# A change to a kernel

A Trainium2 kernel in Tile. Each change is traced through the code before it is run; then its result is given, and at the end why.

## The inputs

From the reference program:

~~~python
D_MODEL = 1024
BATCH = 1
SEQ = 1024
DEPTH = 1
DEC_BATCH = 1
DEC_SEQ = 256
PAST_LEN = 128
DN_HEADS = 4
DN_DK = 128
DN_DV = 128
DN_QK = DN_HEADS * DN_DK
DN_V = DN_HEADS * DN_DV
DN_CHUNK = 64
CONV_K = 5
DN_CONV_CH = 2 * DN_QK + DN_V
SG_GROUPS = 4
SG_GROUP_DIM = 128
SG_WIDTH = SG_GROUPS * SG_GROUP_DIM
SG_CHUNK = 128
N_MEM = 256
XA_HEADS = 4
XA_HEAD_DIM = D_MODEL // XA_HEADS
D_FF = ((8 * D_MODEL + 3 * 256 - 1) // (3 * 256)) * 256
N_IN = DN_CONV_CH + 4 * DN_HEADS + DN_V + 2 * SG_WIDTH + 2 * D_MODEL
EPS = 1e-6
kernel_name = 'hybrid_deltanet_gmlp_memxattn_encoder'
_drawn_inputs = setup_inputs
def setup_inputs(seed: int = 0) -> dict:
    key = jax.random.key(seed)
    ks = iter(jax.random.split(key, 48))
    f32 = jnp.float32
    nrm = lambda shape, fan: jax.random.normal(next(ks), shape, f32) * (fan ** -0.5)
    gain = lambda shape: 1.0 + 0.02 * jax.random.normal(next(ks), shape, f32)
    small = lambda shape: 0.02 * jax.random.normal(next(ks), shape, f32)
    nl = DEPTH
    a_log = jnp.log(jax.random.uniform(next(ks), (nl, 2, DN_HEADS), f32, 1.0, 16.0))
    dt = jnp.exp(jax.random.uniform(next(ks), (nl, 2, DN_HEADS), f32, np.log(1e-3), np.log(1e-1)))
    dt_bias = dt + jnp.log(-jnp.expm1(-dt))
    return {
        'x_prompt': jax.random.normal(next(ks), (BATCH, SEQ, D_MODEL), f32),
        'x_sample': jax.random.normal(next(ks), (DEC_BATCH, DEC_SEQ, D_MODEL), f32),
        'mem_prompt': jax.random.normal(next(ks), (BATCH, N_MEM, D_MODEL), f32),
        'mem_sample': jax.random.normal(next(ks), (DEC_BATCH, N_MEM, D_MODEL), f32),
        'norm_mix_w': gain((nl, D_MODEL)),
        'w_in': nrm((nl, D_MODEL, N_IN), D_MODEL),
        'conv_w': nrm((nl, CONV_K, DN_CONV_CH), CONV_K),
        'dn_a_log': a_log,
        'dn_dt_bias': dt_bias,
        'dn_norm_w': gain((nl, DN_DV)),
        'w_up_a': nrm((nl, DN_V, D_MODEL), DN_V),
        'sg_ln_w': gain((nl, SG_WIDTH)),
        'sg_ln_b': small((nl, SG_WIDTH)),
        'sg_w': nrm((nl, SG_GROUPS, SG_CHUNK, SG_CHUNK), SG_CHUNK),
        'sg_b': small((nl, SG_GROUPS, SG_CHUNK)),
        'w_up_b': nrm((nl, SG_WIDTH, D_MODEL), SG_WIDTH),
        'w_out': nrm((nl, D_MODEL, D_MODEL), D_MODEL),
        'norm_xa_w': gain((nl, D_MODEL)),
        'norm_mem_w': gain((nl, D_MODEL)),
        'xa_w_q': nrm((nl, D_MODEL, D_MODEL), D_MODEL),
        'xa_w_kv': nrm((nl, D_MODEL, 2 * D_MODEL), D_MODEL),
        'xa_w_o': nrm((nl, D_MODEL, D_MODEL), D_MODEL),
        'norm_ffn_w': gain((nl, D_MODEL)),
        'ffn_w_gate_up': nrm((nl, D_MODEL, 2 * D_FF), D_MODEL),
        'ffn_w_down': nrm((nl, D_FF, D_MODEL), D_FF),
        'final_norm_w': gain((D_MODEL,)),
    }
def setup_inputs(seed=0):
    import zlib
    import numpy as np
    out = dict(_drawn_inputs(seed))
    spreads = {}
    factors = {'norm_mix_w': 3.59,
     'dn_norm_w': 7.843,
     'sg_ln_w': 7.599,
     'sg_ln_b': 8.0,
     'sg_b': 8.0,
     'norm_xa_w': 8.0,
     'norm_mem_w': 8.0,
     'norm_ffn_w': 15.284,
     'final_norm_w': 7.883}
    for name, (base, spread) in spreads.items():
        noise = np.random.default_rng([zlib.crc32(name.encode()), seed]).standard_normal(out[name].shape)
        drawn = base * np.exp(spread * noise) if base else spread * noise
        out[name] = __import__('jax').numpy.asarray(drawn.astype(out[name].dtype))
    for name, factor in factors.items():
        out[name] = (out[name] * factor).astype(out[name].dtype)
    return out
~~~

## The kernel

This version passes the check below. Parts that the changes do not touch are left out, as marked.

~~~python
import math
from contextlib import ExitStack
import concourse.bass as bass
import concourse.tile as tile
from concourse import mybir
from concourse._compat import with_exitstack
F32 = mybir.dt.float32
F32R = mybir.dt.float32r
I32 = mybir.dt.int32
AF = mybir.ActivationFunctionType
ALU = mybir.AluOpType
AX = mybir.AxisListType
PSUM = bass.MemoryType.PSUM
DRAM = bass.MemoryType.DRAM
P = 128
D = 1024
KT = D // P
NP, NS = 1024, 256
NTOK = NP + NS
NCH = NTOK // P
NMEM = 256
HEADS = 4
NFF = 2816 // P
EPS = 1e-6
BLOCKS = ((0, 512), (512, 512), (1024, 256))
PAIRS = NFF // 2
GELU_C = 0.044715
GELU_S = math.sqrt(2.0 / math.pi)
C_ID, C_TRI, C_NEG, C_M64, C_M128, C_BD, C_ONE = 0, 128, 384, 640, 768, 896, 900
N_CONST = 901
S_MIX, S_XA, S_MEM, S_FFN, S_FIN, S_CONV, S_DNW, S_LNW, S_LNB = 0, 8, 16, 24, 32, 40, 100, 101, 105
N_SMALL = 109
def f32(ap):
    return ap.bitcast(F32)
# ... lines 35 to 39 left out
class Trunk:
    def __init__(self, ctx, tc, a):
# ... lines 42 to 45 left out
        self.order, self.taken, self.split_done, self.loaded = [], 0, 0, 0
        self.raws, self.tiles = {}, {}
# ... lines 48 to 58 left out
    def main(self, gen):
        for _ in gen:
            self.pump()
    def side(self, gen):
        s = Side(gen, self.clock)
        self.sides.append(s)
        return s
    def finish(self, *which):
        while any(s in self.sides for s in which):
            self.clock = max(self.clock, min(s.at for s in self.sides))
            self.pump()
    def until(self, s, ready):
        while not ready():
            self.clock = max(self.clock, s.at)
            self.pump()
    def mm(self, out, l, r, start=True, stop=True, more=False):
        n = 1
        for x in out.shape[1:]:
            n *= x
        if l.dtype == F32R:
            self.clock += max(n, 16) / 2.4 * (1 if n >= 256 else 4)
        else:
            self.clock += (4 * n / 2.4) if n > 1 else 2
        self.nc.tensor.matmul(out, l, r, start=start, stop=stop, skip_group_check=more)
    def mm3(self, ps, pairs, start=True, stop=True, more=False):
        last = len(pairs) - 1
        for i, (wh, wl, xh, xl) in enumerate(pairs):
            self.mm(ps, wh, xh, start and i == 0, False, more)
            self.mm(ps, wh, xl, False, False, more)
            self.mm(ps, wl, xh, False, stop and i == last, more)
            yield 0
    def tr(self, out, x, ident):
        self.clock += 64
        self.nc.tensor.transpose(out, x, ident)
    def split(self, hi, lo, src, eng=None):
        self.nc.scalar.activation(hi, src, AF.Copy)
        (eng or self.nc.vector).tensor_tensor(out=lo, in0=src, in1=f32(hi), op=ALU.subtract)
    def raw(self):
        return self.wp.tile([P, 1056], F32, tag="raw", name="raw")
    def load(self, i):
        while self.loaded <= i and self.loaded < len(self.order):
            src = self.order[self.loaded][0]
            raw = self.raw()[:, :1024]
            self.nc.sync.dma_start(raw, src)
            self.raws[self.loaded] = raw
            self.loaded += 1
    def split_w(self, i):
        while self.split_done <= i and self.split_done < len(self.order):
            j = self.split_done
            self.load(j)
            key = self.order[j][1]
            p = getattr(self, key)
            hi = p.tile([P, 1024], F32R, tag="whi", name="whi")
            lo = p.tile([P, 1024], F32R, tag="wlo", name="wlo")
            self.split(hi, lo, self.raws.pop(j), self.nc.vector if self.lo_vector else self.nc.gpsimd)
            self.tiles[j] = (hi, lo)
            self.split_done += 1
    def take(self):
        i = self.taken
        self.taken += 1
        self.split_w(i)
        self.load(i + 1)
        return self.tiles.pop(i)
    def ahead(self):
        self.split_w(self.taken)
        self.load(self.taken + 1)
@with_exitstack
def trunk_kernel(ctx: ExitStack, tc: tile.TileContext, a):
    nc = tc.nc
    V, S, G, T, SY = nc.vector, nc.scalar, nc.gpsimd, nc.tensor, nc.sync
    K = Trunk(ctx, tc, a)
    mm, mm3, tr, split = K.mm, K.mm3, K.tr, K.split
    def pool(name, bufs=1, **kw):
        if kw.get("space") != DRAM:
            kw["reuse_waits"] = "tile"
        return tc.tile_pool(name=name, bufs=bufs, **kw)
    cp = ctx.enter_context(pool("const"))
    wp = K.wp = ctx.enter_context(pool("w", 2))
    hp = ctx.enter_context(pool("h"))
    pm = ctx.enter_context(pool("pm", 4, space=PSUM))
    pq = ctx.enter_context(pool("pq", 4, space=PSUM))
    dp = ctx.enter_context(pool("dram", space=DRAM))
    ctx.enter_context(tc.manual_schedule(engines={nc.tensor.engine}))
    fills = [16, 17, 18, 19] + list(range(16))
    plan = []
    n = 0
    for h in range(HEADS):
        for kind in range(3):
            plan.append(("conv", kind, h))
# ... lines 148 to 154 stand in the diff
        elif job[0] == "gate":
            order.append((a["w_g"][job[1]], "wp"))
    order += [(a["w_k"][m], "wp") for m in range(KT)]
    order += [(a["w_v"][h, i], "wp") for h in range(HEADS) for i in range(2)]
    order += [(a["w_ub"][m], "wp") for m in range(KT // 2)]
    order += [(a["w_ua"][m], "wp") for m in range(KT // 2)]
    order += [(a["w_out"][m], "wp" if m < 2 else "wx") for m in range(KT)]
    order += [(a["w_q"][m], "wp") for m in range(KT)]
    order += [(a["w_o"][m], "wp" if m < 2 else "wx") for m in range(KT)]
    K.order = order
    cst = cp.tile([P, N_CONST], F32, name="cst")
    sm = cp.tile([P, N_SMALL], F32, name="sm")
    ident = cst[:, C_ID : C_ID + P]
# ... lines 168 to 171 left out
    one = cst[:, C_ONE : C_ONE + 1]
    def bank(p=pq, tag="b"):
        return p.tile([P, 512], F32, tag=tag, name="bank")
    def wk(w, k, m=P):
        return w[0][:, k * m : (k + 1) * m], w[1][:, k * m : (k + 1) * m]
    def rsqrt(y, x, scratch):
        V.tensor_scalar(out=y.bitcast(I32), in0=x.bitcast(I32), scalar1=-0.5, scalar2=float(0x5F3759DF), op0=ALU.mult, op1=ALU.add)
        for _ in range(3):
            V.scalar_tensor_tensor(out=scratch, in0=y, scalar=-0.5, in1=x, op0=ALU.mult, op1=ALU.mult)
            V.tensor_tensor(out=scratch, in0=scratch, in1=y, op=ALU.mult)
            V.scalar_tensor_tensor(out=y, in0=scratch, scalar=1.5, in1=y, op0=ALU.add, op1=ALU.mult)
    class Norm:
        def __init__(self, p, n):
            self.p, self.n = p, n
            self.acc = p.tile([P, 512], F32, tag="nacc", name="nacc", bufs=2)[:, :n]
            self.k = 0
        def add(self, x, eng=None):
            if self.k == 0:
                S.activation(self.acc, x, AF.Square)
            else:
                sq = self.p.tile([P, 512], F32, tag="nsq", name="nsq", bufs=3)[:, : self.n]
                S.activation(sq, x, AF.Square)
                (eng or V).tensor_tensor(out=self.acc, in0=self.acc, in1=sq, op=ALU.add)
            self.k += 1
        def rest(self, xk, wcol, sink, pace=1300, shared=(), lag=1500, ks=range(KT), inplace=False, ready=None, halves=1, lag2=2800):
            p, n = self.p, self.n
            nb = n // P
            yield lag
            pc = bank()
            for c in range(nb):
                for i in range(halves):
                    mm(pc[:, c : c + 1], self.acc[:, i * n + c * P : i * n + (c + 1) * P], one, i == 0, i == halves - 1)
            y = p.tile([P, 4], F32, tag="nst", name="nst", bufs=2)[:, :nb]
            ms, sc = pc[:, 4 : 4 + nb], pc[:, 8 : 8 + nb]
            V.tensor_scalar(out=ms, in0=pc[:, :nb], scalar1=1.0 / D, scalar2=EPS, op0=ALU.mult, op1=ALU.add)
            rsqrt(y, ms, sc)
            yield lag2
            pb = bank()
            for c in range(nb):
                mm(pb[:, c * P : (c + 1) * P], y[:, c : c + 1].to_broadcast([P, P]), ident)
            while ready is not None and not ready():
                yield 300
            if shared:
                rb = self.acc
                S.activation(rb, pb[:, :n], AF.Copy)
            for k in ks:
                if k in shared:
                    S.activation(xk(k), xk(k), AF.Copy, scale=sm[:, wcol + k : wcol + k + 1])
                    G.tensor_tensor(out=xk(k), in0=xk(k), in1=rb, op=ALU.mult)
                    sink(k, xk(k))
                    continue
                t = xk(k) if shared or inplace else p.tile([P, 512], F32, tag="nsq", name="nt", bufs=3)[:, :n]
                V.scalar_tensor_tensor(out=t, in0=xk(k), scalar=sm[:, wcol + k : wcol + k + 1], in1=pb[:, :n], op0=ALU.mult, op1=ALU.mult)
                sink(k, t)
                yield pace * n / 512
    def norm(p, xk, n, wcol, sink, pace=1300, step=700, lag=1500):
        nm = Norm(p, n)
        for k in range(KT):
            nm.add(xk(k))
            yield step
        yield from nm.rest(xk, wcol, sink, pace, lag=lag)
    def to_h(h, b):
        return lambda k, t: split(h[b][0][:, k, :], h[b][1][:, k, :], t, V if k % 2 else G)
    def act_tiles(p=None):
        p = p or hp
        return [
            (
                p.tile([P, KT, n], F32R, tag=f"hi{b}", name=f"hi{b}"),
                p.tile([P, KT, n], F32R, tag=f"lo{b}", name=f"lo{b}"),
            )
            for b, (_, n) in enumerate(BLOCKS)
        ]
    def proj(ps, w, h, b, ks=range(KT)):
        if (id(h), b) in K.pending:
            K.finish(K.pending.pop((id(h), b)))
        hi, lo = h[b]
        yield from mm3(ps, [(*wk(w, k), hi[:, k, :], lo[:, k, :]) for k in ks], ks[0] == 0, ks[-1] == KT - 1)
    def tile_of(h, evac):
        w = K.take()
        for b, (t0, n) in enumerate(BLOCKS):
            ps = bank(pm)[:, :n]
            yield from proj(ps, w, h, b)
            if b == 0:
                K.ahead()
# ... lines 256 to 259 left out
    ses = ExitStack()
    svp = ses.enter_context(pool("svw", 2))
    xp = ses.enter_context(pool("xin"))
    sv = []
    def x_load(src, t0, n, name):
        x = xp.tile([P, KT, 512], F32, tag="x", name=name)[:, :, :n]
        for k in range(0, KT, 2):
            SY.dma_start(x[:, k : k + 2, :], src[:, k : k + 2, t0 : t0 + n])
        return x
    def sv_raw(half):
        raws = [K.raw() for _ in range(2)]
# ... lines 271 to 314 stand in the diff
    gtd = dp.tile([16, P, NTOK], F32, name="gtd")
    tbd = dp.tile([KT, P, NTOK], F32, name="tbd")
    grd = dp.tile([2, 40, P], F32, name="grd")
    sqd = dp.tile([3, HEADS, P, NS], F32, name="sqd")
    beta = cp.tile([P, 2, 40], F32, name="beta")
    gcol = cp.tile([P, 2, 40], F32, name="gcol")
# ... lines 321 to 337 stand in the diff
    sw = sp.tile([P, 4, P], F32, name="sw")
# ... lines 339 to 345 stand in the diff
        V.tensor_scalar(out=mu[:, cs], in0=mu[:, cs], scalar1=1.0 / 512, scalar2=None, op0=ALU.mult)
# ... lines 347 to 353 stand in the diff
            V.tensor_scalar(out=vg[:, c, :], in0=vg[:, c, :], scalar1=mu[:, c : c + 1], scalar2=rs[:, c : c + 1], op0=ALU.subtract, op1=ALU.mult)
    lns = {}
    def decays():
        S.activation(rows[:, 0:8], rows[:, 0:8], AF.Exp)
        wk5 = sp.tile([P, 5, NCH, 8], F32, name="wk5")
        z, s_, q_, p_, r_ = (wk5[:, i] for i in range(5))
        gm = sp.tile([P, 2, 40], F32, name="gm")
        def cols(dst, d):
            return (
                (dst[:, d, 0:32].rearrange("p (h c) -> p c h", h=4), slice(0, 8)),
                (dst[:, d, 32:40].rearrange("p (h c) -> p c h", h=4), slice(8, 10)),
            )
        S.activation(z, ab[:, :, 0:8], AF.Tanh, scale=0.5)
        for d in range(2):
            for dst, cc in cols(beta, d):
                V.tensor_scalar(out=dst, in0=z[:, cc, 4 * d : 4 * d + 4], scalar1=0.5, scalar2=0.5, op0=ALU.mult, op1=ALU.add)
        V.tensor_tensor(out=r_, in0=ab[:, :, 8:16], in1=rows[:, 8:16].unsqueeze(1).to_broadcast([P, NCH, 8]), op=ALU.add)
        V.scalar_tensor_tensor(out=z, in0=r_, scalar=-1.0, in1=r_, op0=ALU.mult, op1=ALU.max)
        S.activation(z, z, AF.Exp, scale=-1.0)
        yield 1500
        V.tensor_scalar(out=s_, in0=z, scalar1=2.0, scalar2=None, op0=ALU.add)
        V.reciprocal(s_, s_)
        V.tensor_tensor(out=s_, in0=s_, in1=z, op=ALU.mult)
        V.tensor_tensor(out=q_, in0=s_, in1=s_, op=ALU.mult)
        V.tensor_scalar(out=p_, in0=q_, scalar1=1.0 / 17, scalar2=None, op0=ALU.mult)
        for j in (15, 13, 11, 9, 7, 5, 3):
            V.scalar_tensor_tensor(out=p_, in0=p_, scalar=1.0 / j, in1=q_, op0=ALU.add, op1=ALU.mult)
        V.scalar_tensor_tensor(out=p_, in0=p_, scalar=1.0, in1=s_, op0=ALU.add, op1=ALU.mult)
        V.tensor_scalar(out=r_, in0=r_, scalar1=0.0, scalar2=None, op0=ALU.max)
        V.scalar_tensor_tensor(out=p_, in0=p_, scalar=2.0, in1=r_, op0=ALU.mult, op1=ALU.add)
        for d in range(2):
            for dst, cc in cols(gm, d):
                n = cc.stop - cc.start
                V.scalar_tensor_tensor(
                    out=dst, in0=p_[:, cc, 4 * d : 4 * d + 4], scalar=-1.0,
                    in1=rows[:, 4 * d : 4 * d + 4].unsqueeze(1).to_broadcast([P, n, 4]), op0=ALU.mult, op1=ALU.mult)
        gr = sp.tile([40, 2, P], F32, name="gr")
        yield 9000
        pr = bank()
        for d in range(2):
            mm(pr[:40, d * P : (d + 1) * P], gm[:, d, :], tri[d])
        V.tensor_copy(gr, pr[:40, : 2 * P].rearrange("p (d t) -> p d t", d=2))
        SY.dma_start(grd.rearrange("d r t -> r d t"), gr)
        yield 1000
        pt = bank()
# ... lines 399 to 427 stand in the diff
        mm(pw, one.to_broadcast([P, P]), sw.rearrange("p g t -> p (g t)"))
        for g in range(4):
            V.scalar_tensor_tensor(out=bias2[:, g, :], in0=pw[:, g * P : (g + 1) * P], scalar=lnb05[:, g : g + 1], in1=bias2[:, g, :], op0=ALU.mult, op1=ALU.add)
    def mix(g, b, ug):
        t0, n = BLOCKS[b]
        while lns[b] in K.sides:
            yield 300
        yield MIX
        pmx = bank()
        for c in range(n // P):
            mm(pmx[:, c * P : (c + 1) * P], vg[:, t0 // P + c, g * P : (g + 1) * P], sw[:, g, :])
        mx = sp.tile([P, 512], F32, tag="gt", name="mx", bufs=3)[:, :n]
        V.scalar_tensor_tensor(
            out=quad(mx), in0=quad(pmx[:, :n]),
# ... lines 442 to 472 stand in the diff
    des = ExitStack()
    qp = des.enter_context(pool("dn"))
    mine = qp.tile([P, 4], F32, name="mine")
    for i, (x, y) in enumerate(((0, 2), (1, 3), (0, 1), (2, 3))):
        V.scalar_tensor_tensor(out=mine[:, i : i + 1], in0=bdm[:, x : x + 1], scalar=-1.0, in1=bdm[:, y : y + 1], op0=ALU.mult, op1=ALU.subtract)
    def gs():
        return qp.tile([P, 514], F32, tag="gs", name="gs", bufs=3)
    def conv_tile(kind, h, out):
        w = K.take()
        acc = qp.tile([P, NP], F32, tag=f"cv{kind}", name="acc", bufs=1 if kind == 2 else 2)
        wc = S_CONV + 5 * (kind * 4 + h)
        def conv(raw, dst, n):
            for j in range(5):
                wj = sm[:, wc + j : wc + j + 1]
                src = raw[:, j : j + n]
                if j == 0:
                    S.activation(dst, src, AF.Copy, scale=wj)
# ... lines 490 to 493 left out
            S.activation(t, dst, AF.Tanh, scale=0.5)
            yield CONV
            V.scalar_tensor_tensor(out=dst, in0=t, scalar=1.0, in1=dst, op0=ALU.add, op1=ALU.mult)
        def after():
            for b, n in ((0, 510), (1, 514)):
                while len(raws) <= b:
                    yield 300
                yield from conv(raws[b], acc[:, 510 * b : 510 * b + n], n)
            out.append(quad(acc))
            while len(raws) < 3:
                yield 300
            smp = gs()[:, :NS]
            yield from conv(raws[2], smp, NS)
            SY.dma_start(sqd[kind, h], smp)
        def new_raw(*zeros):
            raw = qp.tile([P, 518], F32, tag="craw", name="craw", bufs=3)
            for x in zeros:
                G.memset(raw[:, x : x + 2], 0.0)
            return raw
        raws = []
        K.side(after())
        for b, (t0, n) in enumerate(BLOCKS):
            ps = bank(pm)[:, :n]
            yield from proj(ps, w, x_h, b)
            if b == 0:
                K.ahead()
                first, second = new_raw(0), new_raw(516)
                S.activation(first[:, 2 : 2 + n], ps, AF.Copy)
                G.tensor_copy(second[:, 0:4], first[:, 510:514])
                raws.append(first)
            elif b == 1:
                S.activation(second[:, 4 : 4 + n], ps, AF.Copy)
                raws.append(second)
            else:
                raw = new_raw(0, 258)
                S.activation(raw[:, 2 : 2 + n], ps, AF.Copy)
                raws.append(raw)
# ... lines 531 to 533 left out
    def big(tag, bufs=1):
        return qp.tile([P, 8, P], F32, tag=tag, name=tag, bufs=bufs)
# ... lines 536 to 539 left out
    def dn_batch(bi, qkv, chains):
        cs = slice(8 * bi, 8 * bi + 8)
        cw = qp.tile([P, 20, 8], F32, tag="cw", name="cw", bufs=2)
# ... lines 543 to 548 left out
        for d in range(2):
            gb = big(f"gb{d}")
            SY.dma_start(gb, grd[d, cs, :].unsqueeze(0).to_broadcast([P, 8, P]))
            dec.append(gb)
        yield 2500
        for d in range(2):
            gb = dec[d]
            gc = gcol[:, d, cs]
# ... lines 557 to 560 left out
            V.tensor_tensor(out=bpe_, in0=gl, in1=gc, op=ALU.subtract)
            S.activation(bpe_, bpe_, AF.Exp)
            S.activation(eg_, gc, AF.Exp)
            for c in range(8):
                V.scalar_tensor_tensor(out=gb[:, c, :], in0=gb[:, c, :], scalar=gc[:, c : c + 1], in1=neg[d], op0=ALU.subtract, op1=ALU.add)
# ... lines 566 to 569 left out
            bp.append(bp_), bpe.append(bpe_), egl.append(egl_), eg.append(eg_), neg_eg.append(ne_)
        ssk, ssq, r, scr, r2, iv = (cw[:, i] for i in (0, 1, 2, 3, 6, 7))
        pg = [bank(pm), bank(pm)]
        for b in range(8):
            mm(pg[b // 4][:, (b % 4) * P : (b % 4 + 1) * P], k2[:, b, :], k2[:, b, :])
        junk = gs()[:, :P]
        for b in range(8):
            V.scalar_tensor_tensor(
                out=junk, in0=pg[b // 4][:, (b % 4) * P : (b % 4 + 1) * P], scalar=1.0, in1=ident, op0=ALU.mult, op1=ALU.mult,
# ... lines 579 to 581 left out
        V.tensor_scalar(out=scr, in0=ssk, scalar1=4.0 * EPS, scalar2=None, op0=ALU.add)
        rsqrt(r, scr, r2)
        V.tensor_tensor(out=r2, in0=r, in1=r, op=ALU.mult)
        V.scalar_tensor_tensor(out=iv, in0=r, scalar=0.5, in1=scr, op0=ALU.mult, op1=ALU.mult)
        for d in range(2):
            V.tensor_tensor(out=bp[d], in0=beta[:, d, cs], in1=r2, op=ALU.mult)
            V.tensor_tensor(out=bpe[d], in0=bpe[d], in1=bp[d], op=ALU.mult)
        aT = [big(f"aT{d}", 2) for d in range(2)]
        for hf in range(2):
            hs = slice(4 * hf, 4 * hf + 4)
            pa = bank()
            for c in range(4):
                mm(pa[:, c * P : (c + 1) * P], k2[:, 4 * hf + c, :], q2[:, 4 * hf + c, :])
# ... lines 595 to 606 left out
        for d in range(2):
            for s in range(4):
                q = slice(32 * s, 32 * s + 32)
# ... lines 610 to 620 left out
        for i in range(30, -1, -1):
# ... lines 622 to 624 left out
            V.tensor_tensor(
                out=t3, in0=u3[:, i:, c:].rearrange("p j c -> p c j"),
                in1=XL[:, 32 * i + i : 32 * i + 32].unsqueeze(1).to_broadcast([P, m, n]), op=ALU.mult)
# ... lines 628 to 654 left out
        pc = bank()
# ... lines 656 to 662 left out
        V.tensor_scalar(out=ssq, in0=pc[:, :8], scalar1=4.0 * EPS, scalar2=EPS * P, op0=ALU.add, op1=ALU.mult)
        V.tensor_tensor(out=X[0], in0=X[0], in1=X[1], op=ALU.add)
# ... lines 665 to 700 left out
        halves = [slice(4 * hf, 4 * hf + 4) for hf in range(2)]
# ... lines 702 to 746 left out
        for step in range(nsteps):
            last = step == nsteps - 1
            for grp in groups:
                ws = {}
# ... lines 751 to 802 left out
        sso, ms, t_ = cw[:, 4], cw[:, 5], cw[:, 19]
# ... lines 804 to 807 left out
        V.scalar_tensor_tensor(out=ms, in0=sso, scalar=1.0 / P, in1=ssq, op0=ALU.mult, op1=ALU.add)
        rsqrt(t_, ms, sso)
        yield ROOT[bi]
        V.tensor_tensor(out=o, in0=o, in1=t_.unsqueeze(2).to_broadcast([P, 8, P]), op=ALU.mult)
# ... lines 812 to 825 left out
        S.activation(t, ps, AF.Tanh, scale=0.5)
# ... lines 827 to 831 left out
    def gate_pair(i, j):
        ws = [K.take()]
# ... lines 834 to 845 left out
            t = qp.tile([P, NP], F32, tag=f"cv{kind}", name="acc", bufs=1 if kind == 2 else 2)
# ... lines 847 to 849 left out
    def sample():
# ... lines 851 to 871 left out
        raw = qp.tile([P, 518], F32, tag="craw", name="mraw", bufs=3)[:, :512]
# ... lines 873 to 876 left out
    mhi = hp.tile([P, KT, 512], F32R, tag="hi0", name="mhi")
    mlo = hp.tile([P, KT, 512], F32R, tag="lo0", name="mlo")
# ... lines 879 to 891 left out
    def load_yb():
        for b, (t0, n) in enumerate(BLOCKS):
            hi, lo = yb_h[b]
# ... lines 895 to 899 left out
    def mem_k(m):
        w = K.take()
        ps = bank(pm)
        for k in range(KT):
            wh, wl = wk(w, k)
# ... lines 905 to 913 left out
    def mem_v(h):
        pss = [bank(pm)[:, :256] for _ in range(4)]
        for i in range(2):
            w = K.take()
            for c in range(4):
                cs = slice(c * P, (c + 1) * P)
                for k in range(4):
                    wh, wl = wk(w, k, 256)
# ... lines 922 to 942 left out
    def up_b():
        gate_load()
        for j, (m, b) in enumerate(jobs):
# ... lines 946 to 949 left out
            hi, lo = yb_h[b]
# ... lines 951 to 958 left out
    def load_ya():
        des.close()
        up = K.up = ues.enter_context(pool("up"))
        for b, (t0, n) in enumerate(BLOCKS):
            hi, lo = (up.tile([P, 4, n], F32R, tag=f"{x}{b}", name=f"y{x}{b}") for x in ("hi", "lo"))
# ... lines 964 to 971 left out
        def finish(b, k, t):
            hi, lo = y_h[b]
            V.tensor_tensor(out=t[0], in0=t[0], in1=t[1], op=ALU.mult)
            split(hi[:, k : k + 2, :], lo[:, k : k + 2, :], t[0], V)
        todo = [(b, k) for b in range(3) for k in (0, 2)]
# ... lines 977 to 984 left out
    def rest():
        for m in range(1, KT):
            yield from mem_k(m)
        for h in range(HEADS):
            yield from mem_v(h)
        yield from up_b()
# ... lines 991 to 1006 left out
            ta, tb = (up.tile([P, 512], F32, tag=f"g{x}", name=f"g{x}", bufs=6)[:, :n] for x in "ab")
# ... lines 1008 to 1010 left out
    def up_a():
        for _ in range(3):
            merge_load()
        for j, (m, b) in enumerate(jobs):
# ... lines 1015 to 1018 left out
            hi, lo = y_h[b]
# ... lines 1020 to 1027 left out
    K.lo_vector = False
# ... lines 1029 to 1035 left out
        def parts(self, m, b, ks, ps=None):
# ... lines 1037 to 1046 left out
        def run(self, xsrc, scale, wcol, xpool, store, sinks=None, then=None, ready=None, after=None):
# ... lines 1048 to 1095 left out
    K.wx = wxs.enter_context(pool("wx", 6))
# ... lines 1097 to 1103 left out
    def attend(h, qh, ql, kh, kl, vh, vl, o_h):
        es = {}
        def scores(b, c):
# ... lines 1107 to 1111 left out
            for j in range(2):
                ms = slice(j * 512 + g * NMEM, j * 512 + (g + 1) * NMEM)
# ... lines 1114 to 1130 left out
        todo = [(b, c) for b, (_, n) in enumerate(BLOCKS) for c in range(0, n // P, 2)]
        yield some(todo)
        yield some(todo)
        for b, (t0, n) in enumerate(BLOCKS):
# ... lines 1135 to 1143 left out
            for j in range(2):
# ... lines 1145 to 1155 left out
                else:
                    hi, lo = o_h[b]
# ... lines 1158 to 1161 left out
    for h in range(HEADS):
# ... lines 1163 to 1183 left out
        if h == HEADS - 1:
            o_h = act_tiles()
            raws = []
# ... lines 1187 to 1195 left out
            for b in range(3):
                hi, lo = o_h[b]
                for i in range(3):
                    sl = slice(2 * i, 2 * i + 2)
# ... lines 1200 to 1214 left out
    def sinks(b, x, hs):
        hi, lo = hs[b]
# ... lines 1217 to 1228 left out
    def pair_of(p):
        return tuple(p.tile([P, 1024], F32R, tag=tag, name=tag, bufs=2) for tag in ("whi", "wlo"))
# ... lines 1231 to 1234 left out
    def gu_sa(f):
# ... lines 1236 to 1238 left out
        hi, lo = gu_w[f, 1] = pair_of(wp)
        s = sum_room()
        G.tensor_tensor(out=s[:, 512:], in0=u[:, :512], in1=u[:, 512:], op=ALU.add)
        G.tensor_tensor(out=s[:, :512], in0=s[:, 512:], in1=g[:, :512], op=ALU.add)
# ... lines 1243 to 1248 left out
        G.tensor_tensor(out=s[:, :512], in0=g[:, :512], in1=u[:, :512], op=ALU.add)
        G.tensor_tensor(out=s[:, 512:], in0=gu_w[f, "s2"], in1=g[:, 512:], op=ALU.add)
# ... lines 1251 to 1267 left out
    K.wx = tpool
    r2, t3 = ((Two(), Two()) for _ in range(2))
    def room_of():
        return tuple(tpool.tile([P, 1024], F32R, tag=t, name=t) for t in ("whi", "wlo"))
# ... lines 1272 to 1280 left out
    x0, x1 = room, _ = op.x[:2]
    half = lambda hl, i: tuple(t[:, 4 * i : 4 * i + 4, :] for t in hl)
# ... lines 1283 to 1287 left out
    def combinations():
        normed = K.pending[id(h3), 1]
        while normed in K.sides:
# ... lines 1291 to 1325 left out
    def copied(ps, t=None):
# ... lines 1327 to 1337 left out
        S.activation(t, src, AF.Tanh, scale=0.5)
        V.scalar_tensor_tensor(out=t, in0=t, scalar=1.0, in1=src, op0=ALU.add, op1=ALU.mult)
        return t
    def gate_of(ps, p):
        V.tensor_tensor(out=p, in0=p, in1=ps, op=ALU.add)
# ... lines 1343 to 1345 left out
        V.scalar_tensor_tensor(out=out, in0=u, scalar=sign, in1=t, op0=ALU.mult, op1=ALU.mult)
# ... lines 1347 to 1360 left out
        V.scalar_tensor_tensor(out=r, in0=r, scalar=-1.0, in1=t2, op0=ALU.mult, op1=ALU.subtract)
        SY.dma_start(gq[3, p], r)
        V.tensor_tensor(out=b12, in0=t2, in1=b12, op=ALU.subtract)
        SY.dma_start(gq[4, p], b12)
        t4_ = ff(x2p, "nsq", "t", bufs=3) if f == NFF - 1 else t1
        V.scalar_tensor_tensor(out=t4_, in0=r, scalar=-1.0, in1=t1, op0=ALU.mult, op1=ALU.subtract)
# ... lines 1367 to 1382 left out
        ps = bundles[i]
# ... lines 1384 to 1390 left out
    def b_split(j):
        if j >= 7 * len(bundles):
            return
        ps = bundles[j % len(bundles)]
        t = hp.tile([P, 2, 4, 512], F32R, tag="lo0" if j % 2 else "hi0", name="bhl")
        n = ps.stop - ps.start
        raw = b_raw.pop(j)
        for x in ([0, 1] if n == 3 else [0, 2]):
            sl = slice(x, x + 1 if n == 3 and x == 0 else x + 2)
# ... lines 1400 to 1436 left out
    def sample(ps, w, ks):
# ... lines 1438 to 1440 left out
    def ff_plain():
# ... lines 1442 to 1446 left out
        def first(wg, wu, f):
# ... lines 1448 to 1472 left out
        smp.extend(half(h3[2], i) for i in range(2))
# ... lines 1474 to 1484 left out
    def ff_up(f):
# ... lines 1486 to 1488 left out
        pa, pb = bank(pm), bank(pm)
# ... lines 1490 to 1515 left out
        V.tensor_tensor(out=c22, in0=c22, in1=pe, op=ALU.add)
# ... lines 1517 to 1543 left out
    wa, wb = w_tile(hp, "hi1"), w_tile(hp, "lo1")
# ... lines 1545 to 1550 left out
    def w_load(e, half, us):
        t, k = home[e][us[0]]
        lo, hi = units[us[0]].start, units[us[-1]].stop
# ... lines 1554 to 1557 left out
    def a_prep(i):
# ... lines 1559 to 1572 left out
        elif ph == 4:
            src = p(0, 0)
            V.tensor_tensor(out=src, in0=p(0, 1), in1=p(1, 1), op=ALU.subtract)
        elif ph == 5:
# ... lines 1577 to 1594 left out
    def down_prompt():
        norms = {}
        for b in (1, 0):
            norms[b] = Norm(x2p, 512)
        sums = {}
        for ph, (key, more, half, b, sign) in enumerate(STEPS):
            if not more:
                sums[key] = [bank(pm if key == "a" else pq) for _ in range(4)]
# ... lines 1603 to 1610 left out
            final = (half, b) in ((0, 0), (1, 1), (0, 1), (1, 0)) and ph in (1, 4, 5, 6)
            def evac(m):
                x = x2[b][:, 4 * half + m, :]
                V.scalar_tensor_tensor(out=x, in0=ps[m], scalar=0.5 * sign, in1=x, op0=ALU.mult, op1=ALU.add)
                if final:
                    norms[b].add(x, G)
# ... lines 1617 to 1644 left out
            if ph == 5:
                last_norm(norms[1], 1)
        last_norm(norms[0], 0)
    def last_norm(nm, b):
        t0, n = BLOCKS[b]
        def sink(k, t):
            (SY if k % 2 else S).dma_start(a["yT"][:, k, t0 : t0 + n], t)
        K.side(nm.rest(lambda k: x2[b][:, k, :], S_FIN, sink, PACEF, SHARED[b], LAGF[b], lag2=LAGF2[b]))
    order_s = [2 * p + 1 for p in range(PAIRS)] + [2 * p for p in range(PAIRS)]
    g_s = {}
    def g_room(i, tag, n):
        t = hp.tile([P, 2, n, NS], F32R, tag=tag, name="gs")
        for k in range(i, min(i + n, NFF), 2):
            raw = x2p.tile([P, 512], F32, tag="nsq", name="graw", bufs=3).rearrange("p (k t) -> p k t", k=2)
            for x in range(2):
                SY.dma_start(raw[:, x, :], gsd[order_s[k + x]])
            sl = slice(k - i, k - i + 2)
            split(t[:, 0, sl, :], t[:, 1, sl, :], raw, V)
            for x in range(2):
                g_s[k + x] = t[:, 0, k - i + x, :], t[:, 1, k - i + x, :]
    def sample_loads(u):
        if u == 1:
            g_room(0, "lo2", 4)
        elif u == 3:
            g_room(4, "hi2", 4)
        elif u == 4:
            g_room(8, "lo0", 8)
        elif u == 5:
            x = dpool.tile([P, KT, NS], F32, tag="x2", name="xs2")
            SY.dma_start(x, x2d[:, :, NP:])
            x2.append(x)
    def down_sample():
        for us in ((0,), (1, 2), (3, 4), (5,)):
            w_load(0, 0, us)
        g_room(16, "hi0", 6)
        nm = Norm(x2p, NS)
        his, los = ([t[:, 512 * k : 512 * k + 512] for t in (w0, w1) for k in range(2)] for w0, w1 in zip(pair_of(wp), pair_of(wp)))
        def prep(n):
            if n < 2 * NFF:
                half, i = divmod(n, NFF)
# ... lines 1685 to 1687 left out
                split(his[n % 4], los[n % 4], t[:, k, 512 * half : 512 * half + 512], V)
        for n in range(4):
            prep(n)
        for half in range(2):
            ps = [bank(pm)[:, :NS] for _ in range(4)]
            def product(m, i):
                n = NFF * half + i
                sl = slice(m * P, (m + 1) * P)
                yield from mm3(ps[m], [(his[n % 4][:, sl], los[n % 4][:, sl], *g_s[i])], i == 0, i == NFF - 1)
            for i in range(NFF - 2):
                for m in range(4):
                    yield from product(m, i)
                prep(NFF * half + i + 4)
                if half == 0 and i == 2:
                    for us in ((0,), (1, 2), (3, 4), (5,)):
                        w_load(0, 1, us)
            for m in range(4):
                for i in range(NFF - 2, NFF):
                    yield from product(m, i)
                x = x2[2][:, 4 * half + m, :]
                V.scalar_tensor_tensor(out=x, in0=ps[m], scalar=0.5, in1=x, op0=ALU.mult, op1=ALU.add)
                nm.add(x, V)
            for i in range(NFF - 2, NFF):
                prep(NFF * half + i + 4)
        last_norm(nm, 2)
# ... lines 1713 to 1716 left out
        yield from down_sample()
    K.main(ffn_down())
    K.finish(*K.sides)
FILL = ((0, 0, 5), (0, 0, 4), (0, 0, 4), (0, 0, 0))
FIRST = 12000
LANE = 1.05
SQ, EXP, LEV, LEVT, SCAN = 1800, 4000, 500, 1000, 1000
SC1, SC2, SC3 = 1200, 700, 700
TAIL, ROOT, FIRST_EXP = 3000, (2500, 2500, 2500, 16000, 2500), 3500
YA = 4500
MIX = 6500
A1, A2, A3, A4 = 1200, 800, 2000, 600
# ... lines 1729 to 1735 stand in the diff
    f = {k: np.asarray(v) for k, v in inputs.items()}
    def fm(x):
        return np.ascontiguousarray(x.T.reshape(KT, P, -1).transpose(1, 0, 2))
    def tiles(w):
        k, m = w.shape
        return np.ascontiguousarray(w.reshape(k // P, P, m // P, P).transpose(2, 1, 0, 3)).reshape(m // P, P, k)
    w_in = f["w_in"][0]
    o = {}
    o["xT"] = fm(np.concatenate([f["x_prompt"][0], f["x_sample"][0]], 0))
    o["memT"] = fm(np.concatenate([f["mem_prompt"][0], f["mem_sample"][0]], 0))
    o["w_qkv"] = tiles(w_in[:, :1536])
    o["w_g"] = tiles(np.concatenate([w_in[:, 3088:5136], w_in[:, 1552:2064]], 1))
    o["w_u"] = tiles(w_in[:, 2064:2576])
    sv = np.concatenate([w_in[:, 2576:3088], w_in[:, 1536:1552]], 1)
    o["w_sv"] = np.ascontiguousarray(sv.reshape(KT, P, 2, 264).transpose(2, 1, 0, 3)).reshape(2, P, KT * 264)
# ... lines 1751 to 1756 left out
    o["w_k"] = tiles(kv[:, :D])
    o["w_v"] = np.ascontiguousarray(kv[:, D:].reshape(2, 4, P, 4, 256).transpose(3, 0, 2, 1, 4)).reshape(4, 2, P, 1024)
    o["w_gu"] = tiles(f["ffn_w_gate_up"][0])
    o["w_dn"] = np.ascontiguousarray(f["ffn_w_down"][0].reshape(NFF, P, D))
    col = lambda v: v.reshape(-1, P).T
    conv = f["conv_w"][0].reshape(5, 12, P).transpose(2, 1, 0).reshape(P, 60)
    o["small"] = np.ascontiguousarray(
# ... lines 1764 to 1785 left out
def kernel(**inputs):
# ... lines 1787 to 1800 left out
    y = np.ascontiguousarray(y.transpose(2, 1, 0)).reshape(NTOK, D)
    return np.ascontiguousarray(y[:NP])[None], np.ascontiguousarray(y[NP:])[None]
~~~

## The check

Each version is built for the chip and then run in the instruction-level simulator with its race detector on. The run must end, and the outputs must be finite and agree with the reference within bounds. A version can fail by a data race, a semaphore race, a deadlock, NaN or inf, wrong values, a read of memory that it has not written, or a refusal by the build. The simulator fills memory that was never written with NaN and refuses most reads of bytes that still belong to an earlier tile. Tile gives a tile its slot at its first write; tiles of one tag take their slots in the order in which the code first writes them, while other ready work may be reordered; a deadlock over slots is found when the kernel is built.

## Change 1, to the kernel above

~~~diff
--- before.py
+++ after.py
@@ -148,7 +148,7 @@
             plan += [("gate", i) for i in fills[n : n + FILL[h][kind]]]
             n += FILL[h][kind]
     plan += [("gate", i) for i in fills[n:]]
-    order = [(a["w_u"][g], "wp") for g in range(4)]
+    order = [(a["w_u"][g], "wp") for g in (0, 1, 2, 3, 0, 1)]
     for job in plan:
         if job[0] == "conv":
             order.append((a["w_qkv"][job[1] * 4 + job[2]], "wp"))
@@ -271,44 +271,71 @@
         for i, raw in enumerate(raws):
             SY.dma_start(raw, a["w_sv"][half][:, i * 1056 : (i + 1) * 1056])
         return raws
-    def sv_split(half, raws):
+    def sv_split(half, raws, engs):
         lo = svp.tile([P, 8 * 264], F32R, tag="lo", name="svl")
         hi = svp.tile([P, 8 * 264], F32R, tag="hi", name="svh")
         for i, raw in enumerate(raws):
             sl = slice(i * 1056, (i + 1) * 1056)
-            split(hi[:, sl], lo[:, sl], raw, V if i else G)
+            split(hi[:, sl], lo[:, sl], raw, engs[i])
         sv.append((hi, lo))
-    xs = hp.tile([P, KT, NS], F32, tag="lo1", name="xs")
+    def x_times_w(hi, lo, x, k):
+        w = sm[:, S_MIX + k : S_MIX + k + 1]
+        S.activation(hi, x, AF.Copy, scale=w)
+        V.scalar_tensor_tensor(out=lo, in0=x, scalar=w, in1=f32(hi), op0=ALU.mult, op1=ALU.subtract)
+    def stat(nm, b, halves=1):
+        n = BLOCKS[b][1]
+        nb, c0 = n // P, 2 * b
+        cs = slice(c0, c0 + nb)
+        pc = bank()
+        for c in range(nb):
+            for i in range(halves):
+                mm(pc[:, c : c + 1], nm.acc[:, i * n + c * P : i * n + (c + 1) * P], one, i == 0, i == halves - 1)
+        ms, sc = pc[:, 4 : 4 + nb], pc[:, 8 : 8 + nb]
+        V.tensor_scalar(out=ms, in0=pc[:, :nb], scalar1=1.0 / D, scalar2=EPS, op0=ALU.mult, op1=ALU.add)
+        rsqrt(rcol[:, 0, cs], ms, sc)
+        V.tensor_scalar(out=rcol[:, 1, cs], in0=rcol[:, 0, cs], scalar1=GELU_S * GELU_C, scalar2=None, op0=ALU.mult)
+        V.tensor_scalar(out=rcol[:, 2, cs], in0=ms, scalar1=4.0 * EPS, scalar2=None, op0=ALU.mult)
+    def apply(x, b, pace):
+        n = BLOCKS[b][1]
+        pb = bank()
+        for c in range(n // P):
+            mm(pb[:, c * P : (c + 1) * P], rcol[:, 0, 2 * b + c : 2 * b + c + 1].to_broadcast([P, P]), ident)
+        sink = to_h(x_h, b)
+        for k in range(KT):
+            t = xp.tile([P, 512], F32, tag="nsq", name="nt", bufs=3)[:, :n]
+            V.scalar_tensor_tensor(out=t, in0=x[:, k, :], scalar=sm[:, S_MIX + k : S_MIX + k + 1], in1=pb[:, :n], op0=ALU.mult, op1=ALU.mult)
+            sink(k, t)
+            yield pace
+    def room_h(b):
+        n = BLOCKS[b][1]
+        return tuple(hp.tile([P, KT, n], F32R, tag=f"{x}{b}", name=f"{x}{b}") for x in ("hi", "lo"))
+    xs = hp.tile([P, KT, NS], F32, tag="lo0", name="xs")
+    SY.dma_start(sm, a["small"])
     for k in range(0, KT, 2):
         SY.dma_start(xs[:, k : k + 2, :], a["xT"][:, k : k + 2, NP:])
-    SY.dma_start(sm, a["small"])
     SY.dma_start(cst[:, C_BD:], a["const"][:, C_BD:])
     sv_raw0 = sv_raw(0)
     SY.dma_start(cst[:, :C_BD], a["const"][:, :C_BD])
-    x_h = act_tiles()
-    def first_norm():
-        nm = Norm(xp, 512)
-        for k in range(0, KT, 2):
-            nm.add(xs[:, k : k + 2, :].rearrange("p k t -> p (k t)"))
-        nm.n = NS
-        yield from nm.rest(lambda k: xs[:, k, :], S_MIX, to_h(x_h, 2), 0, lag=0, halves=2)
-    first = K.side(first_norm())
-    sv_split(0, sv_raw0)
+    xsw = hp.tile([P, 2, KT, NS], F32R, tag="hi0", name="xsw")
+    x0w = hp.tile([P, KT, 512], F32R, tag="hi1", name="x0wh"), hp.tile([P, KT, 512], F32R, tag="lo1", name="x0wl")
+    x_h = [None, None, room_h(2)]
+    nm = Norm(xp, 512)
+    for k in range(0, KT, 2):
+        for i in (k, k + 1):
+            x_times_w(xsw[:, 0, i, :], xsw[:, 1, i, :], xs[:, i, :], i)
+        nm.add(xs[:, k : k + 2, :].rearrange("p k t -> p (k t)"))
+    sv_split(0, sv_raw0, (V, V))
     x0 = x_load(a["xT"], 0, 512, "x0")
-    sv_split(1, sv_raw(1))
-    K.finish(first)
+    raws1 = sv_raw(1)
     done = set()
     def other_norms():
-        yield from norm(xp, lambda k: x0[:, k, :], 512, S_MIX, to_h(x_h, 0), 600, 0, LAG0)
-        done.add(0)
         x1_ = x_load(a["xT"], 512, 512, "x1")
-        yield 3000
+        yield X1LAG
         yield from norm(xp, lambda k: x1_[:, k, :], 512, S_MIX, to_h(x_h, 1), 900)
         done.add(1)
         mem = x_load(a["memT"], 0, 512, "mem")
         yield 6000
         yield from norm(xp, lambda k: mem[:, k, :], 512, S_MEM, lambda k, t: SY.dma_start(md[k], t))
-    norms = K.side(other_norms())
     ybd = dp.tile([HEADS, P, NTOK], F32, name="ybd")
     yod = dp.tile([HEADS, P, NTOK], F32, name="yod")
     sgd = dp.tile([HEADS, P, NTOK], F32, name="sgd")
@@ -321,17 +348,18 @@
     h05 = cp.tile([P, 9], F32, name="h05")
     V.tensor_scalar(out=h05, in0=sm[:, S_DNW : S_DNW + 9], scalar1=0.5, scalar2=None, op0=ALU.mult)
     dnw05, lnw05, lnb05 = h05[:, 0:1], h05[:, 1:5], h05[:, 5:9]
-    def gelu2(p, ps, out, n, accum=None):
+    def gelu2(p, ps, out, n, accum=None, r=1.0, rs=GELU_S * GELU_C):
         t = p.tile([P, 512], F32, tag="gt", name="gt", bufs=3)[:, :n]
-        S.activation(t, ps, AF.Square)
+        S.activation(t, ps, AF.Square, scale=r)
         V.scalar_tensor_tensor(out=t, in0=t, scalar=1.0 / GELU_C, in1=ps, op0=ALU.add, op1=ALU.mult)
-        S.activation(t, t, AF.Tanh, scale=GELU_S * GELU_C)
+        S.activation(t, t, AF.Tanh, scale=rs)
         V.scalar_tensor_tensor(out=out, in0=t, scalar=1.0, in1=ps, op0=ALU.add, op1=ALU.mult, accum_out=accum)
     sp = ses.enter_context(pool("sg"))
     ab = sp.tile([P, NCH, 16], F32, name="ab")
     vg = sp.tile([P, NCH, 512], F32, name="vg")
     sums = sp.tile([P, 6, NCH], F32, name="sums")
     s0, s1, var, rs, scr, mu = (sums[:, i, :] for i in range(6))
+    rcol = gcol.rearrange("p d r -> p (d r)")[:, :18].rearrange("p (i c) -> p i c", c=6)
     rows = sp.tile([P, 16], F32, name="rows")
     SY.dma_start(rows[:, 0:8], a["a_log"].to_broadcast([P, 8]))
     SY.dma_start(rows[:, 8:16], a["dt_bias"].to_broadcast([P, 8]))
@@ -339,7 +367,8 @@
     SY.dma_start(sw, a["sg_wT"])
     bias2 = sp.tile([P, 4, P], F32, name="bias2")
     SY.dma_start(bias2, a["sg_b"].unsqueeze(0).to_broadcast([P, 4, P]))
-    def ln(cs):
+    def ln(b):
+        cs = slice(4 * b, min(4 * b + 4, NCH))
         yield 1500
         V.tensor_tensor(out=mu[:, cs], in0=s0[:, cs], in1=s1[:, cs], op=ALU.add)
         V.tensor_scalar(out=scr[:, cs], in0=mu[:, cs], scalar1=-1.0 / 512, scalar2=None, op0=ALU.mult)
@@ -347,7 +376,10 @@
         for c in range(cs.start, cs.stop):
             junk = sp.tile([P, 512], F32, tag="gt", name="junk", bufs=3)
             S.activation(junk, vg[:, c, :], AF.Square, bias=scr[:, c : c + 1], accum_out=var[:, c : c + 1])
-        V.tensor_scalar(out=var[:, cs], in0=var[:, cs], scalar1=1.0 / 512, scalar2=4.0 * EPS, op0=ALU.mult, op1=ALU.add)
+        if b == 1:
+            V.tensor_scalar(out=var[:, cs], in0=var[:, cs], scalar1=1.0 / 512, scalar2=4.0 * EPS, op0=ALU.mult, op1=ALU.add)
+        else:
+            V.scalar_tensor_tensor(out=var[:, cs], in0=var[:, cs], scalar=1.0 / 512, in1=rcol[:, 2, 2 * b : 2 * b + cs.stop - cs.start], op0=ALU.mult, op1=ALU.add)
         yield 2000
         rsqrt(rs[:, cs], var[:, cs], s0[:, cs])
         for c in range(cs.start, cs.stop):
@@ -399,29 +431,27 @@
         for d in range(2):
             tr(pt[:, d * 40 : (d + 1) * 40], gr[:, d, :], ident[:40, :40])
         V.tensor_copy(gcol.rearrange("p d r -> p (d r)"), pt[:, :80])
-    def sgv(b):
-        if b < 2:
-            K.until(norms, lambda: b in done)
-        for half in (0, 1):
-            w = sv[half]
-            nv = 264 if half == 0 else 248
-            for c in range(4 * b, min(4 * b + 4, NCH)):
-                cs = slice((c % 4) * P, (c % 4 + 1) * P)
-                hi, lo = x_h[b]
-                ps = bank(pm)
-                n = 0
-                for k in range(KT):
-                    wh, wl = wk(w, k, 264)
-                    for l, r in ((hi[:, k, cs], wh), (lo[:, k, cs], wh), (hi[:, k, cs], wl)):
-                        mm(ps[:, :264], l, r, n == 0, n == 23)
-                        n += 1
-                    yield 0
-                acc = (s0 if half == 0 else s1)[:, c : c + 1]
-                gelu2(sp, ps[:, :nv], vg[:, c, half * 264 : half * 264 + nv], nv, acc)
-                if half:
-                    V.tensor_copy(ab[:, c, :], ps[:, 248:264])
-        lns[b] = K.side(ln(slice(4 * b, min(4 * b + 4, NCH))))
-        K.ahead()
+    def sgv(half, c, x, scaled, p, late=False):
+        w = sv[half]
+        nv = 264 if half == 0 else 248
+        hi, lo = x
+        cs = slice((c % 4) * P, (c % 4 + 1) * P)
+        ps = bank(p) if p is pm else bank()
+        high = [(k, hi, 0) for k in range(KT)], [(k, lo, 0) for k in range(KT)], [(k, hi, 1) for k in range(KT)]
+        todo = [t for z in zip(*high[:2]) for t in z] + high[2] if late else [t for z in zip(*high) for t in z]
+        for n, (k, l, i) in enumerate(todo):
+            mm(ps[:, :264], l[:, k, cs], wk(w, k, 264)[i], n == 0, n == 23)
+            if n % 3 == 2:
+                yield 0
+        acc = (s0 if half == 0 else s1)[:, c : c + 1]
+        rc = c % 8 + 4 * (c > 4)
+        r = (rcol[:, 0, rc : rc + 1], rcol[:, 1, rc : rc + 1]) if scaled else (1.0, GELU_S * GELU_C)
+        gelu2(sp, ps[:, :nv], vg[:, c, half * 264 : half * 264 + nv], nv, acc, *r)
+        if half:
+            if scaled:
+                V.tensor_scalar(out=ab[:, c, :], in0=ps[:, 248:264], scalar1=r[0], scalar2=None, op0=ALU.mult)
+            else:
+                V.tensor_copy(ab[:, c, :], ps[:, 248:264])
     def bias():
         V.tensor_scalar(out=bias2, in0=bias2, scalar1=0.5, scalar2=None, op0=ALU.mult)
         pw = bank()
@@ -442,31 +472,61 @@
             scalar=lnw05[:, g : g + 1], in1=bias2[:, g, :].unsqueeze(1).to_broadcast([P, n // P, P]), op0=ALU.mult, op1=ALU.add)
         V.tensor_tensor(out=ug, in0=ug, in1=mx, op=ALU.mult)
         SY.dma_start(ybd[g, :, t0 : t0 + n], ug)
-    ws, mixes = [], []
+    ws, mixes = {}, []
     def sgu(g, b):
         t0, n = BLOCKS[b]
-        if len(ws) == g:
-            ws.append(K.take())
+        if g not in ws or b == 1 and g < 2:
+            ws[g] = K.take()
         ps = bank(pm)[:, :n]
         yield from proj(ps, ws[g], x_h, b)
-        if (g, b) in ((0, 2), (0, 1), (2, 2), (3, 2)):
+        if (g, b) in ((0, 2), (0, 0), (1, 0), (2, 1), (3, 1), (0, 1), (1, 1)):
             K.ahead()
         if len(mixes) > 2:
             K.finish(mixes[-3])
         ug = sp.tile([P, 512], F32, tag="ug", name="ug", bufs=3)[:, :n]
         gelu2(sp, ps, ug, n)
         mixes.append(K.side(mix(g, b, ug)))
-    for b in (2, 0, 1):
-        K.main(sgv(b))
-        if b == 2:
-            bias()
-        elif b == 1:
-            K.side(decays())
-        K.main(sgu(0, b))
-        K.main(sgu(1, b))
-    for g in (2, 3):
-        for b in (2, 0, 1):
+    xsw_ = xsw[:, 0], xsw[:, 1]
+    stat(nm, 2, 2)
+    for c in (8, 9):
+        K.main(sgv(0, c, xsw_, True, pm, c == 8))
+    for k in range(KT):
+        x_times_w(x0w[0][:, k, :], x0w[1][:, k, :], x0[:, k, :], k)
+    nm = Norm(xp, 512)
+    for k in range(KT):
+        nm.add(x0[:, k, :])
+    sv_split(1, raws1, (G, G))
+    for c in range(4):
+        K.main(sgv(0, c, x0w, True, pm))
+        if c == STAT0:
+            stat(nm, 0)
+    sample = K.side(apply(xs, 2, 500))
+    for c in (8, 9):
+        K.main(sgv(1, c, xsw_, True, pq))
+    lns[2] = K.side(ln(2))
+    K.finish(sample)
+    x_h[0] = room_h(0)
+    normed = K.side(apply(x0, 0, 1200))
+    for c in range(4):
+        K.main(sgv(1, c, x0w, True, pm))
+    lns[0] = K.side(ln(0))
+    x_h[1] = room_h(1)
+    K.finish(normed)
+    K.ahead()
+    norms = K.side(other_norms())
+    bias()
+    for g in (0, 2):
+        for b in (2, 0):
             K.main(sgu(g, b))
+            K.main(sgu(g + 1, b))
+    K.until(norms, lambda: 1 in done)
+    for half in (0, 1):
+        for c in range(4, 8):
+            K.main(sgv(half, c, x_h[1], False, pm))
+    lns[1] = K.side(ln(1))
+    K.side(decays())
+    for g in (2, 3, 0, 1):
+        K.main(sgu(g, 1))
     K.finish(*K.sides)
     ses.close()
     K.lo_vector = True
@@ -1729,7 +1789,8 @@
 DEC, CONV = 1200, 600
 LAGS, LAGS2, COMB = 17000, 9000, 1500
 PACE1 = 1500
-LAG0, LAGF, LAGF2, PACEF = 7500, (8000, 6000, 1500), (9000, 9000, 2800), 1000
+STAT0, X1LAG = 2, 3000
+LAGF, LAGF2, PACEF = (8000, 6000, 1500), (9000, 9000, 2800), 1000
 SHARED = ((1, 4, 6), (1, 3, 5, 7), (1, 3, 6))
 def _layout(inputs):
     import numpy as np
~~~

### Trace

1. The diff, hunk by hunk.
 - `order`: the four `w_u` entries become six, (0, 1, 2, 3, 0, 1), in the `wp` tags `raw`, `whi` and `wlo`.
 - Setup: `sv_split` takes its engines. New are `x_times_w`, `stat`, `apply` and `room_h`. `xs` moves from tag `lo1` to `lo0`, `xsw` takes `hi0`, and `x0w` takes `hi1`/`lo1`. `first_norm` and the block-0 norm go.
 - `gelu2` gains `r` and `rs`. `rcol` is a [P, 3, 6] view of `gcol`'s first 18 columns.
 - `ln(b)` takes a block number, and its epsilon is scaled for b != 1.
 - `sgv` becomes per half and per chunk, with optional scaling by `rcol`.
 - The driver: new order of `stat`, `sgv`, `apply`, `ln` and `sgu`; `ws` becomes a dict.
 - Constants: `STAT0, X1LAG = 2, 3000`, and `LAG0` goes.

2. Weight order. Does each `take()` hand out the right tile within two `whi` slots?
 - `sgu(0,2)` takes 0, and its `ahead` splits 1. `sgu(1,2)` takes 1.
 - `sgu(0,0)` issues tile 0's last use, then `ahead` splits 2 into that slot. `ahead` at (1,0) finds `split_done` = 3 and does nothing.
 - `sgu(2,2)` takes 2. `sgu(3,2)` takes 3, whose slot was tile 1's, last used at (1,0).
 - At b = 1, tiles 2 and 3 are still in `ws`. `ahead` after (2,1) splits 4 into tile 2's slot. `b == 1 and g < 2` then takes 4 at (0,1) and 5 at (1,1), which are `w_u[0]` and `w_u[1]` again.
 - The next take is index 6, the first entry after the six. At most two `raw` tiles are open at a time. The order holds.

3. `hp` tags with one slot each. Is any old tile accessed after its successor's first write?
 - `xs` (`lo0`) is last read by `apply(xs, 2, 500)`, and `K.finish(sample)` stands before `x_h[0] = room_h(0)`.
 - `xsw` (`hi0`) is last read by `sgv(1, c, xsw_, True, pq)`, also before that line.
 - `x0w` is last read by `sgv(1, c, x0w, True, pm)`; `x_h[1]` is first written inside `other_norms`, which starts later.
 - Sizes: `xsw` is 2·8·256·4 = 16 KiB per partition, equal to KT·512·4, and `xs` is 8 KiB. No slot grows.
 - The `x` tag: `x0` is read last by `normed`, finished before `other_norms` loads `x1_`. No cycle appears here.

4. Arithmetic of the scaling.
 - `stat` for b = 2 uses n = 256, nb = 2, halves = 2, so it reads `acc` columns 0:128 and 256:384, then 128:256 and 384:512. That matches `nm.add` over k pairs. Output partitions are tokens, as in `sgv`, where x is the stationary operand.
 - With r = ms^-1/2, `Square(scale=r)`, `+1/GELU_C`, `*ps` and `Tanh(scale=r*S*C)` give tanh(S(r·ps + C(r·ps)^3)). The output lacks one factor r, which the LayerNorm cancels if epsilon becomes 4·EPS·ms; `rcol[:, 2]` holds exactly that.
 - Column map: `rc = c % 8 + 4 * (c > 4)` gives 4, 5 for c = 8, 9 and 0..3 for c = 0..3; `stat` writes 4:6 for b = 2 and 0:4 for b = 0. `ln(0)` reads 0:4 and `ln(2)` reads 4:6. The indices agree.

5. Operand legality in `stat`. `rsqrt(rcol[:, 0, cs], ms, sc)` has y in SBUF and x and scratch in PSUM; each VectorE instruction then has at most one PSUM tensor input, the limit the Trainium skill's page "PSUM — Partial Sum Buffer" gives. GpSimd touches only SBUF in `sv_split(1, raws1, (G, G))`. The scales are [P, 1] fp32 operands, which "ScalarE: Activation LUTs" allows as per-partition pointers.

6. Who writes `rcol` before each read? First trips, in traced order.
 - `stat(nm, 2, 2)` writes columns 4:6 of all three rows. Then `sgv(0, 8, ...)` and `sgv(0, 9, ...)` read columns 4 and 5. Those reads follow their writes.
 - Next is `for c in range(4): K.main(sgv(0, c, x0w, True, pm))`, then `if c == STAT0: stat(nm, 0)` with `STAT0` = 2.
 - Trip c = 0: `main` is `for _ in gen`, so the generator runs to its end before `main` returns. After its 24 matmuls it evaluates `r = (rcol[:, 0, 0:1], rcol[:, 1, 0:1])` and calls `gelu2`, which issues `S.activation(t, ps, AF.Square, scale=r)`. No line has written column 0 of `rcol` yet.
 - Trip c = 1 reads column 1 and trip c = 2 reads column 2, both likewise unwritten. Only after trip 2 does `stat(nm, 0)` write columns 0:4. Trip c = 3 reads a written column.

7. Can something else fill those bytes or defer the read?
 - `rcol` aliases `gcol`, whose other printed write is `V.tensor_copy(gcol.rearrange(...), pt[:, :80])` in `decays`, started as a side after `ln(1)`, much later.
 - `gcol` is a single named tile in `cp`, so no earlier generation under that name exists.
 - Could scheduling move `stat` ahead of the ScalarE reads? Dependencies follow traced order: a read traced before a write makes the write wait for the read, so the reordering is forbidden. The order is fixed on every schedule.
 - No side is active at that point: `sample` starts after this loop and `norms` later still, so `pump` inserts nothing that writes it.
 - The consequence follows: three `Square` activations and three `Tanh` activations take a scale from never-written SBUF, which the simulator holds as NaN. If execution went on, the NaN would pass through `vg` and `s0` of chunks 0 to 2.

8. Remaining places.
 - `ab` at half 1 comes after `stat(nm, 0)`, so those scales are written.
 - `apply(x0, 0, 1200)` also comes after it.
 - `decays` overwrites `gcol` after `ln(0)` and `ln(2)` have been traced, since `decays` starts after the whole `sgu` phase for blocks 2 and 0, whose `mix` waits with `while lns[b] in K.sides`.
 - `mix` finds `lns[2]`, `lns[0]` and `lns[1]` assigned before each use.
 - The definition of `md` is in lines left out and is not judged.

9. Weighing. Weight order, slots, shapes and algebra hold. The `STAT0 = 2` placement makes chunks 0, 1 and 2 of half 0 read `rcol` columns before their only timely writer. This is certain on every schedule and comes early in the run. NaN would be its follow-on effect; the first event is the read of unwritten bytes. The forecast is a failure by a read of memory never written.

Verdict before the run: it reads memory that it has not written, or goes out of bounds (chance of passing: 3 in 100).

### Result

The version read memory that it had not written, or went out of bounds.

~~~text
RuntimeError: Attempt to read data for sbuf tensor gcol_152 (id: 26) accessed memory that's uninitialized
~~~

## Trying a fix

Step 6 names the fault: the message's `gcol_152` is the tile under the view `rcol`, and `STAT0 = 2` lets chunks 0 to 2 read columns 0 to 2 before `stat(nm, 0)` writes them. The repair must place that write before the loop.

~~~diff
--- before.py
+++ after.py
@@ -497,8 +497,7 @@
         nm.add(x0[:, k, :])
     sv_split(1, raws1, (G, G))
+    stat(nm, 0)
     for c in range(4):
         K.main(sgv(0, c, x0w, True, pm))
-        if c == STAT0:
-            stat(nm, 0)
     sample = K.side(apply(xs, 2, 500))
     for c in (8, 9):
@@ -1790,5 +1789,5 @@
 LAGS, LAGS2, COMB = 17000, 9000, 1500
 PACE1 = 1500
-STAT0, X1LAG = 2, 3000
+X1LAG = 3000
 LAGF, LAGF2, PACEF = (8000, 6000, 1500), (9000, 9000, 2800), 1000
 SHARED = ((1, 4, 6), (1, 3, 5, 7), (1, 3, 6))
~~~

`stat(nm, 0)` now writes columns 0:4 of all three rows before any chunk of block 0 reads a scale; chunks 8 and 9 already follow their own `stat`. Its matmuls wait for `nm.acc`, which depends only on `x0` and earlier work, so no cycle arises, and it still takes one of the four `pq` banks. The remaining risk is a second fault that the stopped run hid, in later or left-out lines; the printed order shows none. Chance of passing: 85 in 100.

The patched version passed the check.

In this run the check found no read of unwritten bytes and no second fault behind it; the patched version was not run on a chip. The patch cures the fault. It gives up the placement after chunk 2: the `stat(nm, 0)` matmuls now stand ahead of all four chunks' matmuls in the manually ordered TensorE queue. That the repair "must" place the write before the loop was too strict: by the code, holding back the `gelu2` calls of chunks 0 to 2 until after `stat(nm, 0)` would also do, since `pm` has four banks.

## Why change 1 failed

The rule is the checker's: an SBUF read such as that of the scales here needs an earlier write. Before the change, `sgv` waited for block 0 with `K.until(norms, lambda: b in done)`, its `x_h` operand was already normalised, and `gelu2` took no scale from SBUF. A chip would be harmed too: by the code, three chunks of half 0 would be scaled by whatever those bytes held, so `vg` and `s0` would be wrong.

The trace in hindsight. Step 6 decided it: it ran trips 0, 1 and 2 and saw that `main` exhausts each generator. Step 7 closed the escape through reordering; its count of three `Square` and three `Tanh` reads recounts, as does the column map in step 4. Step 8 declined to judge `md`, defined in left-out lines, and the verdict did not rest on it. The stop says nothing of the later weight order in step 2, but the patched version keeps the tags and `order` of that step and passed.

To carry over. When a change makes a loop read parts of a tile that other code fills, as here a normalisation factor moved out of the operand into a later scale, list for each trip the part it reads and the statement, in traced order, that writes that part. A write placed inside the same loop after the reading call comes too late for that trip's read and for those of the trips before it.
